# Issuing the first input load in the entry block, ahead of the start-up barrier, with its own completion semaphore

A Trainium2 kernel in Tile, reviewed for correctness before it was run.

## The reference

~~~python
import numpy as np
def setup_inputs():
    batch, seq, dim = (32, 512, 2048)
    return {'x': np.random.randn(batch, seq, dim).astype(np.float32)}
def reference(x: np.ndarray) -> np.ndarray:
    half_dim = x.shape[-1] // 2
    x1, x2 = (x[..., :half_dim].copy(), x[..., half_dim:].copy())
    silu_x1 = x1 * (1 / (1 + np.exp(-x1)))
    return (silu_x1 * x2).astype(np.float32)
import numpy as _np_drawn
_drawn = setup_inputs
def setup_inputs():
    _np_drawn.random.seed(145520721)
    return _drawn()
~~~

## The kernel before

This version passed the check below.

~~~python
from contextlib import ExitStack
import concourse.bass as bass
import concourse.tile as tile
from concourse import bass_utils, mybir
from concourse._compat import with_exitstack
@with_exitstack
def kernel_body(
    ctx: ExitStack,
    tc: tile.TileContext,
    x: bass.AP,
    out: bass.AP,
):
    nc = tc.nc
    P = nc.NUM_PARTITIONS
    x_flat = x.flatten_outer_dims()
    out_flat = out.flatten_outer_dims()
    num_rows, in_cols = x_flat.shape
    half = in_cols // 2
    dt = x_flat.dtype
    K = 8
    KC = 2
    PLAN = [K] * (num_rows // (P * K))
    xs = [nc.alloc_sbuf_tensor(f"xs{j}", [P, K, in_cols], dt).ap() for j in range(2)]
    os = [nc.alloc_sbuf_tensor(f"os{j}", [P, K, half], dt).ap() for j in range(2)]
    plan = []
    row = 0
    for k in PLAN:
        plan.append((row, k))
        row += P * k
    assert row == num_rows
    n_tiles = len(plan)
    def view(flat, i):
        row0, k = plan[i]
        return flat[row0:row0 + P * k].rearrange("(p k) d -> p k d", k=k)
    ctx.enter_context(tc.manual_schedule())
    loaded = {}
    def load(i):
        xt = xs[i % 2]
        nc.scalar.dma_start(out=xt[:, :plan[i][1], :], in_=view(x_flat, i))
        loaded[i] = xt
    load(0)
    load(1)
    for i in range(n_tiles):
        k = plan[i][1]
        xt = loaded.pop(i)
        last = i == n_tiles - 1
        ov = view(out_flat, i)
        ot = os[i % 2]
        for c in range(0, k, KC):
            ce = min(c + KC, k)
            nc.scalar.activation(
                out=ot[:, c:ce, :],
                in_=xt[:, c:ce, :half],
                func=mybir.ActivationFunctionType.Silu,
            )
            nc.vector.tensor_mul(
                out=ot[:, c:ce, :],
                in0=ot[:, c:ce, :],
                in1=xt[:, c:ce, half:],
            )
            if last:
                nc.sync.dma_start(out=ov[:, c:ce, :], in_=ot[:, c:ce, :])
        if not last:
            nc.sync.dma_start(out=ov, in_=ot[:, :k, :])
        if i + 2 < n_tiles:
            load(i + 2)
_INS = ['x']
_OUTS = [((32, 512, 1024), 'float32')]
def kernel(**inputs):
    import numpy as _np
    import concourse.bacc as _bacc
    import concourse.tile as _tile
    from concourse import mybir as _mybir
    from concourse.bass_utils import run_bass_kernel_spmd as _run
    nc = _bacc.Bacc("TRN2", target_bir_lowering=False, num_devices=1)
    arrays, args = {}, []
    for name in _INS:
        a = _np.ascontiguousarray(inputs[name])
        if a.dtype.kind in "iu":
            a = a.astype(_np.int64)
        arrays[f"in_{name}_dram"] = a
        args.append(nc.dram_tensor(f"in_{name}_dram", a.shape, _mybir.dt.from_np(a.dtype), kind="ExternalInput").ap())
    for i, (shape, dtype) in enumerate(_OUTS):
        dt = _mybir.dt.from_np(_np.dtype(dtype))
        args.append(nc.dram_tensor(f"out_{i}_dram", shape, dt, kind="ExternalOutput").ap())
    with _tile.TileContext(nc) as tc:
        kernel_body(tc, *args)
    r = _run(nc, [arrays], core_ids=[0])
    got = tuple(r.results[0][f"out_{i}_dram"] for i in range(len(_OUTS)))
    return got[0]
~~~

## The change

The kernel streams sixteen tiles through two input and two output buffers and computes silu(x1) * x2. The change starts the first 8 MiB load earlier. It builds that DMA with the scheduler's instruction hook removed, moves the instruction into the entry block just before the Activation engine's first drain, and gives it a dedicated semaphore. The Activation queue waits for 16 on that semaphore before the first Silu, so the load overlaps kernel start-up while the rest of the pipeline stays as it was.

~~~diff
--- before.py
+++ after.py
@@ -37,10 +37,24 @@
     def load(i):
         xt = xs[i % 2]
         nc.scalar.dma_start(out=xt[:, :plan[i][1], :], in_=view(x_flat, i))
         loaded[i] = xt
-    load(0)
+    landed = tc.alloc_semaphore("first_landed")
+    hook = nc.pop_inst_callback()
+    body = nc.cur_bb.bb
+    nc.scalar.dma_start(out=xs[0][:, :plan[0][1], :], in_=view(x_flat, 0)).then_inc(landed, 16)
+    first = body.instructions[-1]
+    body.instructions = body.instructions[:-1]
+    nc.push_inst_callback(hook)
+    head = nc.main_func.blocks[0]
+    at = next(
+        j for j, ins in enumerate(head.instructions)
+        if ins.engine == first.engine and type(ins).__name__ == "InstDrain"
+    )
+    head.instructions = head.instructions[:at] + [first] + head.instructions[at:]
+    loaded[0] = xs[0]
     load(1)
+    nc.scalar.wait_ge(landed, 16)
     for i in range(n_tiles):
         k = plan[i][1]
         xt = loaded.pop(i)
         last = i == n_tiles - 1
~~~

## The check

The check is the build for the chip, then a run in the instruction-level simulator with its race detector on. The run must end, and the outputs must be finite and agree with the reference within bounds. The ways it can end:

A. it passes
B. a data race: two accesses to the same memory (SBUF, PSUM or DRAM) that nothing orders, a PSUM bank conflict among them
C. a semaphore race: a wait that different increments can meet, or an increment or clear that is not ordered with a wait and can change what the wait sees
D. deadlock or hang: instructions wait on each other for ever, whether the build finds the cycle, the simulator stops, or the run times out
E. NaN or inf turns up in an output or on the way
F. wrong values: finite, but they differ from the reference by more than the check allows
G. a read of memory that was never written or still holds another tile's data, or an access out of bounds
H. the build refuses the kernel: no space, an operand or instruction that the hardware rules do not allow, or a check of the builder such as low-precision accumulation
I. the chip stops the program with an error

## The review, before the run

**Hidden write to `xs[0]`.** The hook is popped while the first DMA is built, so Tile sees no writer for `xs[0]` on trip 0. Nothing generated orders readers of `xs[0]` after that DMA. Only `nc.scalar.wait_ge(landed, 16)` does.
- Silu on trip 0 runs on Activation, after the wait in the same queue. The body runs under `tc.manual_schedule()`, so traced order should hold and the wait should stay ahead of the first activation.
- `tensor_mul` on trip 0 reads `xt[:, c:ce, half:]` of `xs[0]` on Vector, which never waits on `landed`. It also reads `ot[:, c:ce, :]`, which the Silu of the same chunk wrote, so Tile makes Vector wait for that activation. The chain is DMA, `landed`, Activation wait, Silu, Vector. It holds for each of the four chunks.

**Reuse of `xs[0]`.** `load(2)` is issued on Activation after trip 0. Its write-after-read on the Silus and muls is tracked, because those instructions passed through the restored hook. Its write-after-write on the hidden DMA is closed by the earlier wait in the same queue. From trip 2 on, all loads are visible to Tile.

**`xs[1]`, `os[0]`, `os[1]`.** These are unchanged. `load(1)` is traced after `nc.push_inst_callback(hook)` and targets the other buffer.

**Semaphore counts.** One DMA increments `landed` by 16, and one wait asks for 16. The Trainium skill, "DMA: Bandwidth & Descriptors", says only the full 16 means all data has landed. No second DMA shares `landed`, so no other transfer can fill the count. There is no loop back edge: `range(n_tiles)` unrolls 16 trips, 16384 / (128 * 8). A clear at the kernel tail would follow a barrier that Activation reaches only after its wait.

**Clear at kernel start.** If the entry block cleared semaphores on another engine, the hoisted increment would race with that clear. Nothing shown puts such a clear there.

**Placement.** The DMA goes immediately before Activation's first `InstDrain`, so any register set-up on that engine still precedes it. It needs only the external input and `xs[0]`. Neither is produced in the entry block, and `xs[0]` has its own allocation. The drain and barrier do not depend on the transfer, and the DMA waits on nothing, so no cycle arises. Any constants set up in the entry block are still guarded by the unchanged barrier.

**List surgery.** `body.instructions[-1]` is taken right after `dma_start(...).then_inc(...)`, so it should be the DMA with its increment attached. Both blocks get a newly assigned list, which works whether the attribute is a live list or a copy. If one `dma_start` emitted more than one instruction, a stray would remain in the body. A static access pattern gives no reason for that.

**Shapes, space, numerics.** The slice and view match the old `load(0)`, with k = 8. SBUF holds 128 KiB of input plus 64 KiB of output per partition, as before. Silu, the multiply and the stores are untouched.

**Least trusted place.** This is the hand-written `nc.scalar.wait_ge(landed, 16)` passing through the scheduler's hook. If wait assignment dropped or moved it, Silu would read `xs[0]` unordered with the DMA: a race. Manual scheduling and a semaphore from `tc.alloc_semaphore` both suggest the combination is supported. A builder refusal of the moved instruction comes next.

Chances: A 0.64, B 0.09, C 0.08, D 0.05, E 0.02, F 0.01, G 0.03, H 0.07, I 0.01.

Forecast: A

## The result

The version deadlocked.

~~~text
DeadlockException: Deadlock detected!
  line 100, in kernel: with _tile.TileContext(nc) as tc:
~~~

## The repair

A later version passed the same check. Against the failing version:

~~~diff
--- before.py
+++ after.py
@@ -3,6 +3,15 @@
 import concourse.tile as tile
 from concourse import bass_utils, mybir
 from concourse._compat import with_exitstack
+def issue_ahead_of_the_first_barrier(nc):
+    head, body = nc.main_func.blocks[:2]
+    load = next(ins for ins in body.instructions if type(ins).__name__ == "InstDMACopy")
+    at = next(
+        j for j, ins in enumerate(head.instructions)
+        if ins.engine == load.engine and type(ins).__name__ == "InstDrain"
+    )
+    body.instructions = [ins for ins in body.instructions if ins.name != load.name]
+    head.instructions = head.instructions[:at] + [load] + head.instructions[at:]
 @with_exitstack
 def kernel_body(
     ctx: ExitStack,
@@ -20,8 +29,8 @@
     K = 8
     KC = 2
     PLAN = [K] * (num_rows // (P * K))
-    xs = [nc.alloc_sbuf_tensor(f"xs{j}", [P, K, in_cols], dt).ap() for j in range(2)]
-    os = [nc.alloc_sbuf_tensor(f"os{j}", [P, K, half], dt).ap() for j in range(2)]
+    in_pool = ctx.enter_context(tc.tile_pool(name="in_pool", bufs=2))
+    out_pool = ctx.enter_context(tc.tile_pool(name="out_pool", bufs=2))
     plan = []
     row = 0
     for k in PLAN:
@@ -32,34 +41,21 @@
     def view(flat, i):
         row0, k = plan[i]
         return flat[row0:row0 + P * k].rearrange("(p k) d -> p k d", k=k)
+    nc.at_finalize(issue_ahead_of_the_first_barrier)
     ctx.enter_context(tc.manual_schedule())
     loaded = {}
     def load(i):
-        xt = xs[i % 2]
+        xt = in_pool.tile([P, K, in_cols], dt, name="xt")
         nc.scalar.dma_start(out=xt[:, :plan[i][1], :], in_=view(x_flat, i))
         loaded[i] = xt
-    landed = tc.alloc_semaphore("first_landed")
-    hook = nc.pop_inst_callback()
-    body = nc.cur_bb.bb
-    nc.scalar.dma_start(out=xs[0][:, :plan[0][1], :], in_=view(x_flat, 0)).then_inc(landed, 16)
-    first = body.instructions[-1]
-    body.instructions = body.instructions[:-1]
-    nc.push_inst_callback(hook)
-    head = nc.main_func.blocks[0]
-    at = next(
-        j for j, ins in enumerate(head.instructions)
-        if ins.engine == first.engine and type(ins).__name__ == "InstDrain"
-    )
-    head.instructions = head.instructions[:at] + [first] + head.instructions[at:]
-    loaded[0] = xs[0]
+    load(0)
     load(1)
-    nc.scalar.wait_ge(landed, 16)
     for i in range(n_tiles):
         k = plan[i][1]
         xt = loaded.pop(i)
         last = i == n_tiles - 1
         ov = view(out_flat, i)
-        ot = os[i % 2]
+        ot = out_pool.tile([P, K, half], dt, name="ot")
         for c in range(0, k, KC):
             ce = min(c + KC, k)
             nc.scalar.activation(
~~~

## Which parts matter

Each of these was run through the same check:

- only the part of the repair at lines 6 to 6 (from `@with_exitstack`) of the failing version: deadlocked, as before
- the repair without its part at lines 35 to 35 (from `ctx.enter_context(tc.manual_schedule())`) of the failing version: passed the check

## Why

**The fault.** The increment and the wait on `landed` sit on opposite sides of what Tile traces. In code order:

1. `hook = nc.pop_inst_callback()` switches off the per-instruction hook.
2. The holder, the only increment of `landed`, is built: `nc.scalar.dma_start(...).then_inc(landed, 16)`. Tile does not record it.
3. `body.instructions = body.instructions[:-1]` removes it from the body.
4. `nc.push_inst_callback(hook)` switches tracing back on, the DMA is spliced into `head`, and `load(1)` is traced.
5. The waiter is traced: `nc.scalar.wait_ge(landed, 16)`.

The message names `with _tile.TileContext(nc) as tc:`. Tile schedules and assigns waits while that context exits, before `_run` starts the simulator. At that point the recorded instructions hold a wait for 16 on `landed` and no instruction that raises it.

By this reading the value stays at 0 and the wait never clears. Behind it on Activation stand every Silu and `load(2)` to `load(15)`. The `tensor_mul`s on Vector wait for the Silus, and the stores on sync wait for the `tensor_mul`s. Only `load(1)`, which comes before the wait, is free. There is no cycle of two instructions. The waiter comes later in the code than the holder, and the holder is missing from what Tile schedules.

**What removes it.** The repair deletes the hidden DMA, its semaphore and the wait, and puts back a plain `load(0)`. Tile now sees the writer of the first buffer and generates the order for its readers. This is a cure: the hand-made wait is gone and a tracked dependency does its work.

The early issue is kept by another route. `nc.at_finalize(issue_ahead_of_the_first_barrier)` registers a function that takes the first `InstDMACopy` of the body and puts it before the first `InstDrain` of its engine in the entry block. It is deferred to finalization, and the passing result shows that it does not upset Tile's scheduling.

**What the runs decide.**
- The part at line 6 only defines the helper. Alone it still deadlocked, because nothing calls it and the hidden DMA and the wait remain.
- The part at line 35 registers the helper. The repair without it passed, so the hoist is no part of the cure.
- The full repair hoists to the same place and passes. A first load ahead of the drain is therefore not in itself a deadlock.
- The move from `alloc_sbuf_tensor` to `in_pool` and `out_pool` was not run apart from the rest. The version before the change used the same raw buffers and passed, so raw buffers alone are not the fault.

The smallest repair that a run supports is to return to the earlier text: `load(0)`, with no `landed` and no `wait_ge`. That version passed. Adding only the `at_finalize` hoist to it, with raw buffers kept, was not run.

**Not settled.** The message names no instruction, engine or semaphore. No run drops `wait_ge` alone, or keeps the DMA traced while keeping the wait. That the wait is the stuck instruction rests on its being the only hand-written wait in the change. What Tile does internally under `tc.manual_schedule()` to find the deadlock is not shown.

## On a chip

Nothing shown says that a chip would hang: the build stopped, so no program existed to run. By the code, the DMA would stand in the entry block ahead of the wait on the same Activation queue and supply the 16 it asks for, so the objection appears to be the build's alone (not run).

## The review in hindsight

The review began from the decisive fact: "Tile sees no writer for `xs[0]` on trip 0." It applied this to the data and not to the semaphore. The same popped hook that hid the write also hid `.then_inc(landed, 16)`.

The count "One DMA increments `landed` by 16, and one wait asks for 16" was made over the final program. The step "the DMA waits on nothing, so no cycle arises" was tested only against the order in which the engines would run. Neither was repeated over the instructions Tile itself schedules, although a deadlock can be found at build time.

The wait was rightly named as the least trusted place, but the risk imagined was that it would be dropped or moved. That it might be kept, with nothing visible to satisfy it, was not considered. "Manual scheduling and a semaphore from `tc.alloc_semaphore` both suggest the combination is supported" was inferred from names and left unchecked.

The order of three lines would have shown the imbalance, though not how the build treats it: `pop_inst_callback` before the DMA, `push_inst_callback` after it, and `wait_ge` after that. The increment is outside the trace and the wait is inside it. D received 0.05.

## What to carry to other kernels

When a change builds an instruction outside the framework's tracing, count semaphores twice: once over the final program, and once over only what the scheduler records. A traced wait whose sole increment is untraced is a suspect for a build-time deadlock even if the emitted order would satisfy it. Here a version that traced the load normally, let the framework order its readers, and moved the instruction in a finalize step passed the check; such a move still needs its own check of what the moved instruction waits on and increments. The Trainium skill's "Debugging Trainium Hangs" lists an unsatisfiable set of semaphore waits among the usual causes of a hang, so for each hand-written wait ask who can see its increment.
